# A change to a kernel

A Trainium2 kernel in Tile. Each change is traced through the code before it is run; then its result is given, and at the end why.

## The inputs

From the reference program:

~~~python
D_MODEL = 1024
BATCH = 1
SEQ = 256
DEPTH = 2
GRID_W = 64
CTX_LEN = 256
QBLOCK = 128
ROPE_BASE = 10000.0
EPS = 1e-6
RNN_WIDTH = D_MODEL
RNN_BLOCKS = 8
RNN_BLOCK_W = RNN_WIDTH // RNN_BLOCKS
CONV_W = 4
LRU_C = 8.0
MLA_HEADS = 16
MLA_Q_RANK = 3 * D_MODEL // 8
MLA_KV_RANK = D_MODEL // 4
MLA_NOPE = 64
MLA_ROPE = 32
MLA_V = 64
MLA_SCALE = (MLA_NOPE + MLA_ROPE) ** -0.5
DIFF_HEADS = 8
DIFF_HD = 64
DIFF_V = 2 * DIFF_HD
DIFF_SCALE = DIFF_HD ** -0.5
FFN_HIDDEN = -(-8 * D_MODEL // (3 * 256)) * 256
N_BRANCH = 3
IN_SPLITS = (RNN_WIDTH, RNN_WIDTH, MLA_Q_RANK, MLA_KV_RANK, MLA_ROPE,
             DIFF_HEADS * 2 * DIFF_HD, DIFF_HEADS * 2 * DIFF_HD, DIFF_HEADS * DIFF_V,
             N_BRANCH * D_MODEL)
IN_COLS = sum(IN_SPLITS)
kernel_name = "hybrid_rglru_mla_diffattn_dit_prefix"
~~~

The reference program's inputs, by name, type and shape:

~~~text
x: float32 [1, 256, 1024]
c: float32 [1, 1024]
ctx: float32 [1, 256, 1024]
c_ctx: float32 [1024]
w_mod: float32 [2, 1024, 6144]
b_mod: float32 [2, 6144]
norm1_g: float32 [2, 1024]
norm2_g: float32 [2, 1024]
w_in: float32 [2, 1024, 8864]
conv_w: float32 [2, 4, 1024]
conv_b: float32 [2, 1024]
lru_wa: float32 [2, 2, 8, 128, 128]
lru_ba: float32 [2, 2, 1024]
lru_wi: float32 [2, 2, 8, 128, 128]
lru_bi: float32 [2, 2, 1024]
lru_lambda: float32 [2, 2, 1024]
mla_qn_g: float32 [2, 384]
mla_w_uq: float32 [2, 384, 1536]
mla_kvn_g: float32 [2, 256]
mla_w_ukv: float32 [2, 256, 2048]
mla_q_g: float32 [2, 96]
mla_k_g: float32 [2, 96]
diff_q_g: float32 [2, 64]
diff_k_g: float32 [2, 64]
diff_lambda: float32 [2, 4, 64]
diff_subln_g: float32 [2, 128]
w_br_a: float32 [2, 1024, 1024]
w_br_b: float32 [2, 1024, 1024]
w_br_c: float32 [2, 1024, 1024]
w_out: float32 [2, 1024, 1024]
w_ffn_in: float32 [2, 1024, 5632]
w_ffn_out: float32 [2, 2816, 1024]
~~~

## The kernel

This version passes the check below. Parts that the changes do not touch are left out, as marked.

~~~python
import math
from collections import deque
from contextlib import ExitStack
import concourse.bass as bass
import concourse.tile as tile
from concourse import mybir
from concourse.masks import make_identity
from concourse._compat import with_exitstack
F32 = mybir.dt.float32
F32R = mybir.dt.float32r
I32 = mybir.dt.int32
AF = mybir.ActivationFunctionType
ALU = mybir.AluOpType
AX = mybir.AxisListType
PSUM = bass.MemoryType.PSUM
P = 128
D = 1024
KT = 8
SEQ = 256
CTX = 256
T = SEQ + CTX
LAYERS = 2
HID = 2816
FT = HID // P
GRID_W = 64
EPS = 1e-6
N1, N2, CW, CB, BA, BI, LA, QN, KVN, SUB, GQ, GK, BM = 0, 8, 16, 48, 56, 72, 88, 104, 107, 109, 110, 111, 112
NPRM = 160
RQ, RK, RDQ, RDK = 0, 32, 64, 128
NROW = 192
W_RX, W_RG, W_MG, W_DQ, W_DK, W_DV, W_BA, W_BB, W_BC, W_OUT, W_G, W_U = 0, 4, 8, 20, 24, 28, 32, 36, 40, 44, 48, 59
NPAIR = 70
MODT = [(0, s) for s in range(2, 6)] + [(1, s) for s in range(6)]
MODX = 3
WB = 3
PRE = (9000, 4500)
MLA_STEP = (2000, 2000)
DIFF_ROW = (3000, 2500)
DIFF_STEP = (3000, 4000)
RX_SHARE = (0.55, 0.65)
RG_SHARE = (1.0, 0.8)
PACE = (0.6, 1.6, 1.8)
WEIGHTS_FIRST = 90
NORMS_FIRST = 300
PAIR_FIRST = 2000
@with_exitstack
def tile_hybrid(ctx: ExitStack, tc: tile.TileContext, xt, cvec, cwide, prm, row, dlam, rope, wmod, wmod0, wmodt, wfm, wcq, wckv, wuq, wukv, wlru, wfo, out):
    nc = tc.nc
    V = nc.vector
    A = nc.scalar
    G = nc.gpsimd
    const = ctx.enter_context(tc.tile_pool(name="const", bufs=1))
    lay = ctx.enter_context(tc.tile_pool(name="lay", bufs=1))
    sm = ctx.enter_context(tc.tile_pool(name="sm", bufs=4))
    big = ctx.enter_context(tc.tile_pool(name="big", bufs=5))
    wp = ctx.enter_context(tc.tile_pool(name="wp", bufs=WB))
    dram = ctx.enter_context(tc.tile_pool(name="dram", bufs=1, space=bass.MemoryType.DRAM))
    nc.scalar.preload_act_table_set("natural_log_exp_and_others")
    cv = const.tile([P, KT, 2], F32, name="cv")
    nc.sync.dma_start(cv, cvec)
    x = big.tile([P, KT, T], F32, tag="big", name="x0")
# ... lines 62 to 64 left out
    for l in range(LAYERS):
        pt_ = const.tile([P, NPRM], F32, name=f"prm{l}")
        nc.sync.dma_start(pt_, prm[l])
        prmt.append(pt_)
        modt.append(const.tile([P, 6, 2, KT], F32, name=f"mod{l}"))
    pp = ctx.enter_context(tc.tile_pool(name="pp", bufs=1, space=PSUM, reuse_waits="tile"))
    def ps_mm(name):
        return pp.tile([P, 512], F32, tag="mm", name=name, bufs=3)
    def ps_tr(name):
        return pp.tile([P, 512], F32, tag="tr", name=name, bufs=2)
    spare, banks = [None], [None]
    def three_banks(stage):
        if spare[0] is not None:
            spare[0].close()
        spare[0] = ctx.enter_context(ExitStack())
        banks[0] = spare[0].enter_context(tc.tile_pool(name=stage, bufs=1, space=PSUM, reuse_waits="tile"))
    three_banks("sc")
    singles = [3]
    def ps_sc(name):
        return banks[0].tile([P, 512], F32, tag="sc", name=name, bufs=singles[0])
    turn = [0]
    five = [0]
    def ps_five(name):
        five[0] += 1
        return (ps_mm, ps_tr, ps_mm, ps_tr, ps_mm)[(five[0] - 1) % 5](name)
    def ps_any(name):
        turn[0] += 1
        return (ps_mm, ps_mm, ps_tr, ps_tr, ps_sc, ps_sc, ps_mm, ps_sc)[(turn[0] - 1) % 8](name)
    ident = const.tile([P, P], F32, name="ident")
    make_identity(nc, ident)
    ones = const.tile([P, P], F32, name="ones")
    V.memset(ones, 1.0)
    eps1 = const.tile([P, 1], F32, name="eps1")
    V.memset(eps1, EPS)
    def f(ap):
        return ap.bitcast(F32)
    def split(dH, dL, src, scale=None):
        if scale is None:
            return A.activation(dH, src, AF.Copy), V.tensor_tensor(out=dL, in0=src, in1=f(dH), op=ALU.subtract)
        else:
            A.activation(dH, src, AF.Copy, scale=scale)
            V.scalar_tensor_tensor(out=dL, in0=src, scalar=scale, in1=f(dH), op0=ALU.mult, op1=ALU.subtract)
# ... lines 107 to 111 left out
    def stage():
        ring["st"] = (ring["st"] + 1) % (WB + len(more["st"]))
        if ring["st"] < WB:
            return wp.tile([P, 1024], F32, tag="st", name="st")
        return more["st"][ring["st"] - WB]
    def wload(src, n=1024, now=True):
# ... lines 118 to 121 left out
        st = stage()
        nc.sync.dma_start(st[:, :n], src)
        ring["w"] = (ring["w"] + 1) % (WB + len(more["w"]))
        if ring["w"] < WB:
            H = wp.tile([P, 1024], F32R, tag="wh", name="wh")
            L = wp.tile([P, 1024], F32R, tag="wl", name="wl")
        else:
            H, L = more["w"][ring["w"] - WB]
# ... lines 130 to 141 left out
    def ahead(srcs):
        ready.extend([(str(src), *wload(src, n, False)) for src, n in srcs])
    slow = deque()
    pace = [0.0, 0.0]
    def slow_step(n):
        while n > 0 and slow:
            try:
                next(slow[0])
                n -= 1
            except StopIteration:
                slow.popleft()
    def mm3(ps, wH, wL, xH, xL, start, stop, skip=False):
        nc.tensor.matmul(ps, wH, xH, start=start, stop=False, skip_group_check=skip)
        nc.tensor.matmul(ps, wH, xL, start=False, stop=False, skip_group_check=skip)
        nc.tensor.matmul(ps, wL, xH, start=False, stop=stop, skip_group_check=skip)
    def rsqrt(ss, scale, eps, n, name, add=None, soon=False):
        v = sm.tile([P, n], F32, tag="rqv", name=name + "v", bufs=2)
        t = sm.tile([P, n], F32, tag="rqt", name=name + "t", bufs=2)
        y = sm.tile([P, n], F32, tag="rqy", name=name, bufs=8)
# ... lines 161 to 178 left out
    def issue_after(b, a):
        tc.add_manual_dep(b.ins, a.ins.name, mybir.DependencyInfo(mybir.DependencyClass.NoSync, mybir.DependencyReason.DATA), reason="one table for all")
    queue = deque()
    credit = [0.0]
    def fill(ns):
        credit[0] += ns
        while credit[0] > 0 and queue:
            try:
                credit[0] -= next(queue[0])
            except StopIteration:
                queue.popleft()
        if not queue:
            credit[0] = 0.0
    def flush():
        while queue:
            fill(1e6)
    def run(gen):
        for _ in gen:
            pass
    def mm_ns(n):
        return n / 2.4 + 2.5
    cth = const.tile([P, KT, 2], F32, name="cth")
# ... lines 201 to 203 left out
    cs = const.tile([P, KT, 32], F32, name="cs")
# ... lines 205 to 216 left out
        ms = mst()
# ... lines 218 to 226 left out
    def mod_vectors(wk, t_sq, soon, later):
        i0 = min(soon + later)
        cb = wk.tile([P, 2, D // 2], F32, tag="cb", name="cb", bufs=1)
        sums = wk.tile([P, len(soon + later), 2, 2, KT], F32, tag="sums", name="sums", bufs=1)
        def conds(h):
            nc.sync.dma_start(cb.rearrange("p v k -> p (v k)"), cwide[h])
            for v in range(2):
                tz = t_sq()
                A.activation(tz, cb[:, v, :], AF.Tanh, scale=0.5)
                V.scalar_tensor_tensor(out=cb[:, v, :], in0=tz, scalar=1.0, in1=cb[:, v, :], op0=ALU.add, op1=ALU.mult)
        def part(i, h):
            for t in range(KT):
                st = wk.tile([P, D // 2], F32, tag="ms", name="ms", bufs=2)
                nc.sync.dma_start(st, wmodt[i, h, t])
                junk = t_sq()
                for v, o in ((0, junk), (1, st)):
                    issue_after(V.scalar_tensor_tensor(out=o, in0=st, scalar=1.0, in1=cb[:, v, :], op0=ALU.mult, op1=ALU.mult, accum_out=sums[:, i - i0, h, v, t:t + 1]), low[0])
                yield 0
        def done(i):
            l, s = MODT[i]
            V.tensor_tensor(out=sums[:, i - i0, 0], in0=sums[:, i - i0, 0], in1=sums[:, i - i0, 1], op=ALU.add)
            b = prmt[l][:, BM + s * KT:BM + (s + 1) * KT].unsqueeze(1).to_broadcast([P, 2, KT])
            V.scalar_tensor_tensor(out=modt[l][:, s, :, :], in0=sums[:, i - i0, 0], scalar=0.5, in1=b, op0=ALU.mult, op1=ALU.add)
        conds(0)
        for i in soon:
            yield from part(i, 0)
        conds(1)
        for i in soon:
            yield from part(i, 1)
            done(i)
        for i in later:
            yield from part(i, 1)
        if later:
            conds(0)
        for i in later:
            yield from part(i, 0)
            done(i)
    def halves(TQ):
        return [(0, 0, SEQ)] + ([(1, SEQ, T)] if TQ == T else [])
    def norm_stats(TQ, ps, t_sq, *cuts):
        held = {}
        def sq(x, t, n=1):
            s = t_sq()[:, :n * TQ]
            i = A.activation(s.rearrange("p (n c) -> p n c", n=n), x[:, t:t + n, :TQ], AF.Square)
            if t == 0:
                first_sq[0] = i
            part = sum(t >= c for c in cuts)
            if part in held:
                V.tensor_tensor(out=s, in0=s, in1=held[part], op=ALU.add)
            held[part] = s
        def total(part):
            s = held.pop(part)
            n = s.shape[1] // TQ
            for i in range(n):
                nc.tensor.matmul(ps[:, :TQ], ones, s[:, i * TQ:(i + 1) * TQ], start=(part == 0 and i == 0), stop=(part == len(cuts) and i == n - 1), skip_group_check=True)
        return sq, total
    def norm_rstd(c0, c1, ps, rstd, switch=True):
        ln = A.activation(rstd[:, c0:c1], ps[:, c0:c1], AF.Ln, scale=1.0 / D, bias=eps1)
        if switch:
            both = nc.scalar.preload_act_table_set("natural_log_exp_and_others")
            issue_after(both, first_sq[0])
            issue_after(ln, both)
        A.activation(rstd[:, c0:c1], rstd[:, c0:c1], AF.Exp, scale=-0.5)
    def norm_gain(l, TQ, gcol, ssc):
        am = sm.tile([P, 2, KT], F32, tag="am", name="am", bufs=2)
        for v, c0, c1 in halves(TQ):
            V.scalar_tensor_tensor(out=am[:, v, :], in0=modt[l][:, ssc, v, :], scalar=1.0, in1=prmt[l][:, gcol:gcol + KT], op0=ALU.add, op1=ALU.mult)
        return am
    def norm_out(l, t, tokens, x, rstd, am, ssh, u, hH, hL):
        for v, c0, c1 in tokens:
            last_out[0] = V.scalar_tensor_tensor(out=u[:, c0:c1], in0=x[:, t, c0:c1], scalar=am[:, v, t:t + 1], in1=rstd[:, c0:c1], op0=ALU.mult, op1=ALU.mult)
        for v, c0, c1 in tokens:
            sh = modt[l][:, ssh, v, t:t + 1]
            last_h[0] = A.activation(hH[:, t, c0:c1], u[:, c0:c1], AF.Identity, bias=sh)
            V.scalar_tensor_tensor(out=hL[:, t, c0:c1], in0=u[:, c0:c1], scalar=sh, in1=f(hH[:, t, c0:c1]), op0=ALU.add, op1=ALU.subtract)
    def big_pair(name, TQ):
        if TQ == T:
            return [big.tile([P, KT, T], F32R, tag="big", name=name + c) for c in "HL"]
        b = big.tile([P, KT, 2, TQ], F32R, tag="big", name=name)
        return b[:, :, 0, :], b[:, :, 1, :]
    def fm_block(l, widx, i):
        return wfm[l, widx + i // 2, i % 2], 1024
    def gemm_fm(l, widx, npair, xH, xL, TQ, ps_, consume, k_first=False):
        one = 2 * TQ <= 512
        for p in range(npair):
# ... lines 312 to 316 left out
            for hf in range(2):
                H, L = wload(*fm_block(l, widx, 2 * p + hf))
                H = H.rearrange("p (k n) -> p k n", n=256)
                L = L.rearrange("p (k n) -> p k n", n=256)
# ... lines 321 to 332 left out
    def gemm_two(l, widx, xHL, consume):
        pss = [ps_any(f"ps{j}") for j in range(2)]
        for hf in range(2):
            H, L = wload(*fm_block(l, widx, hf))
            H = H.rearrange("p (k n) -> p k n", n=256)
            L = L.rearrange("p (k n) -> p k n", n=256)
# ... lines 339 to 345 left out
    def gemm_halves(l, widx, xH, xL, ps_, consume, k_first, then=None):
        pss = [ps_(f"ps{j}") for j in range(2)]
        W = []
        for hf in range(2):
            W.append([w_.rearrange("p (k n) -> p k n", n=256) for w_ in wload(*fm_block(l, widx, hf))])
        for v, c0, c1 in halves(T):
            order = [(j, k) for k in range(KT) for j in range(2)] if k_first else [(j, 4 * hf + kk) for hf in range(2) for j in range(2) for kk in range(4)]
            for j, k in order:
                H, L = W[k // 4]
                mm3(pss[j][:, c0:c1], H[:, k % 4, j * P:(j + 1) * P], L[:, k % 4, j * P:(j + 1) * P], xH[:, k, c0:c1], xL[:, k, c0:c1], v == 0 and k == 0, k == KT - 1, True)
                if k == KT - 1:
                    consume(v, c0, c1, j, pss[j])
            if then is not None:
                then(v, c0, c1)
    def gemm_tm(l, widx, xH, xL, toks, ps_, consume):
        pss = [ps_(f"pst{i}").rearrange("p (t n) -> p t n", t=2) for i in range(len(toks) // 2)]
        for hf in range(2):
            H, L = wload(wfm[l, widx, hf])
            H = H.rearrange("p (k n) -> p k n", n=256)
            L = L.rearrange("p (k n) -> p k n", n=256)
# ... lines 366 to 373 left out
    def layer_params(l, t_tmp, after):
        pm = prmt[l]
        lam_init = lam_inits[l]
        rw = lay.tile([P, NROW], F32, tag="rw", name="rw")
        nc.sync.dma_start(rw, row[l])
        def lt(shape, name):
            return lay.tile(shape, F32, tag=name, name=name)
# ... lines 381 to 383 left out
        for key, o, n, tc0, ts0 in (("q", RQ, 32, 0, 32), ("k", RK, 32, 0, 32), ("dq", RDQ, 64, 64, 128), ("dk", RDK, 64, 64, 128)):
            tb = lt([P, 2, 2, n], f"tab{key}")
            g = rw[:, o:o + n]
            gb = g.unsqueeze(1).to_broadcast([P, 2, n])
            V.tensor_tensor(out=tb[:, 0], in0=ropet[:, :, tc0:tc0 + n], in1=gb, op=ALU.mult)
            g2 = g.rearrange("p (i two) -> p i two", two=2)
            for e in range(2):
                V.tensor_tensor(
                    out=tb[:, 1].rearrange("p t (i two) -> p t i two", two=2)[:, :, :, e],
                    in0=ropet[:, :, ts0:ts0 + n].rearrange("p t (i two) -> p t i two", two=2)[:, :, :, e],
                    in1=g2[:, :, 1 - e].unsqueeze(1).to_broadcast([P, 2, n // 2]),
                    op=ALU.mult,
                )
            tabs[key] = tb
        gkk = lt([P, 1], "gkk")
        V.memset(gkk, 1.0)
        first = [V.tensor_tensor(out=gkk[0:64], in0=pm[0:64, GQ:GQ + 1], in1=pm[0:64, GK:GK + 1], op=ALU.mult)]
        gsub = lt([P, 1], "gsub")
        first.append(V.tensor_scalar(out=gsub, in0=pm[:, SUB:SUB + 1], scalar1=1.0 - lam_init, scalar2=None, op0=ALU.mult))
        dlr = t_tmp()
        nc.sync.dma_start(dlr[:, :256], dlam[l])
        r4 = dlr[:, :256].rearrange("p (a b d) -> p a b d", a=2, b=2)
        dl = r4[:, :, 0, :]
        V.tensor_tensor(out=dl, in0=dl, in1=r4[:, :, 1, :], op=ALU.mult)
        dls = lt([P, 2], "dls")
        V.tensor_reduce(out=dls, in_=dl, axis=AX.X, op=ALU.add)
        A.activation(dls, dls, AF.Exp)
        nlam = lt([P, 1], "nlam")
        V.tensor_tensor(out=nlam, in0=dls[:, 1:2], in1=dls[:, 0:1], op=ALU.subtract)
        V.tensor_scalar(out=nlam, in0=nlam, scalar1=lam_init, scalar2=None, op0=ALU.subtract)
        la = pm[:, LA:LA + 16]
        ax = lt([P, 16], "ax")
        first.append(V.tensor_scalar(out=ax, in0=la, scalar1=-1.0, scalar2=None, op0=ALU.mult))
        V.tensor_tensor(out=ax, in0=ax, in1=la, op=ALU.max)
        ey = lt([P, 16], "ey")
        A.activation(ey, ax, AF.Exp, scale=-1.0)
        sv = lt([P, 16], "sv")
        V.tensor_scalar(out=sv, in0=ey, scalar1=2.0, scalar2=None, op0=ALU.add)
        V.reciprocal(out=sv, in_=sv)
        V.tensor_tensor(out=sv, in0=sv, in1=ey, op=ALU.mult)
        s2 = lt([P, 16], "s2")
        V.tensor_tensor(out=s2, in0=sv, in1=sv, op=ALU.mult)
        po = lt([P, 16], "po")
        V.memset(po, 1.0 / 19)
        for n in range(17, 0, -2):
            V.tensor_tensor(out=po, in0=po, in1=s2, op=ALU.mult)
            V.tensor_scalar(out=po, in0=po, scalar1=1.0 / n, scalar2=None, op0=ALU.add)
        V.tensor_tensor(out=po, in0=po, in1=sv, op=ALU.mult)
        V.tensor_scalar(out=ax, in0=la, scalar1=-1.0, scalar2=0.0, op0=ALU.mult, op1=ALU.max)
        nsp = lt([P, 2, KT], "nsp")
        V.scalar_tensor_tensor(out=nsp.rearrange("p a b -> p (a b)"), in0=po, scalar=2.0, in1=ax, op0=ALU.mult, op1=ALU.add)
        V.tensor_scalar(out=nsp, in0=nsp, scalar1=-4.0, scalar2=None, op0=ALU.mult)
        hb = lt([P, 2, 2, KT], "hb")
        first.append(V.tensor_scalar(out=hb.rearrange("p a b c -> p (a b c)"), in0=pm[:, BA:BA + 32], scalar1=0.5, scalar2=None, op0=ALU.mult))
        for i in first:
            issue_after(i, after)
        return rw, tabs, gkk, gsub, nlam, nsp, hb
    xspill = dram.tile([P, KT, SEQ], F32, name="xspill")
    yspill = dram.tile([P, KT, T], F32, name="yspill")
    for l in range(LAYERS):
        last = l == LAYERS - 1
        TQ = SEQ if last else T
        qtoks = [0, 1] if last else [0, 1, 2, 3]
        nq = len(qtoks)
        alltoks = [0, 1, 2, 3]
        pm, md = prmt[l], modt[l]
        with ExitStack() as c1:
            wk = c1.enter_context(tc.tile_pool(name=f"wk{l}", bufs=2, reuse_waits="tile"))
            c2 = ExitStack()
            tk = c2.enter_context(tc.tile_pool(name=f"tk{l}", bufs=2, reuse_waits="tile"))
            def tmp(tag, bufs, shape=(P, 512), dt=F32, name=None):
                return wk.tile(list(shape), dt, tag=tag, name=name or tag, bufs=bufs)
            def t_tok(name):
                return tk.tile([P, 384], F32, tag="tok", name=name, bufs=8)
            def t_qk(name, dt=F32R):
                return tmp("qk", 6, dt=dt, name=name)
            def t_cq(name, dt=F32R):
                return tmp("cq", 10, dt=dt, name=name)
            def t_v(name, dt=F32R):
                return tmp("v", 6, dt=dt, name=name)
            def t_p(name):
                return tmp("p", 4, name=name)
            def t_pt(name, dt=F32R):
                return tmp("pt", 6, dt=dt, name=name)
            def t_sc():
                return tmp("sc", 2, name="scr")
            if l == 0:
                ps_n, rstd = ps_sc("ps_norm"), t_v("rstd", F32)
                sq, total = norm_stats(T, ps_n, lambda: t_p("sq"), 6)
                for t in range(KT):
                    sq(x, t)
                    if t in (5, 7):
                        total((t - 5) // 2)
                norm_rstd(0, T, ps_n, rstd, False)
                mstage = big.tile([P, 4, 1024], F32, tag="big", name="mstage")
                hH = big.tile([P, KT, T], F32R, tag="big", name="hH")
                hL = big.tile([P, KT, T], F32R, tag="big", name="hL")
            if last:
                room = big.tile([P, 4, 1024], F32R, tag="big", name="room")
                more["w"] = [(room[:, 0, :], room[:, 1, :]), (room[:, 2, :], room[:, 3, :])]
            acc = big.tile([P, KT, T], F32, tag="big", name="acc")
            if last:
                flat = acc.rearrange("p k t -> p (k t)")
                more["st"] = [flat[:, i * 1024:(i + 1) * 1024] for i in (2, 3)]
                acc = flat[:, :KT * TQ].rearrange("p (k t) -> p k t", k=KT)
            oH, oL = big_pair("o", TQ)
            def rope_tm(dst, src, tb, tt, H, n):
                c = tb[:, 0, tt, :].unsqueeze(1).to_broadcast([P, H, n])
                V.tensor_tensor(out=dst, in0=src, in1=c, op=ALU.mult)
                t2 = tk.tile([P, 256], F32, tag="rp", name="rp", bufs=1)
                t2v = t2[:, :H * n].rearrange("p (h d) -> p h d", h=H)
                for e in range(2):
                    V.tensor_tensor(
                        out=t2v.rearrange("p h (i two) -> p h i two", two=2)[:, :, :, e],
                        in0=src.rearrange("p h (i two) -> p h i two", two=2)[:, :, :, 1 - e],
                        in1=tb[:, 1, tt, :].rearrange("p (i two) -> p i two", two=2)[:, :, e].unsqueeze(1).to_broadcast([P, H, n // 2]),
                        op=ALU.mult,
                    )
                V.tensor_tensor(out=dst, in0=dst, in1=t2v, op=ALU.add)
            def softmax_raw(S, sc_ap, dst, total=None):
                st = sm.tile([P, 4], F32, tag="st4", name="st4", bufs=12)
                V.tensor_reduce(out=st[:, 0:1], in_=S, axis=AX.X, op=ALU.max, negate=True)
                V.tensor_tensor(out=st[:, 1:2], in0=st[:, 0:1], in1=sc_ap, op=ALU.mult)
                A.activation(dst, S, AF.Exp, scale=sc_ap, bias=st[:, 1:2], accum_out=st[:, 2:3] if total is None else total)
                if total is None:
                    V.reciprocal(out=st[:, 3:4], in_=st[:, 2:3])
                return st[:, 3:4]
            def probs_T(pl, pc, moved):
                res = {}
                for kts in ((2,), (3,), (0, 1)) if pc else ((2, 3), (0, 1)):
                    pt = ps_tr("ptr")
                    for o, kt in enumerate(kts):
                        for i, p_ in enumerate(pl):
                            nc.tensor.transpose(pt[:, o * 256 + i * P:o * 256 + (i + 1) * P], p_[:, kt * P:(kt + 1) * P], ident)
                    if len(kts) == 1:
                        for i, p_ in enumerate(pc):
                            nc.tensor.transpose(pt[:, 256 + i * P:256 + (i + 1) * P], p_[:, (kt - 2) * P:(kt - 1) * P], ident)
                    ps = moved(pt)
                    for o, kt in enumerate(kts):
                        n = 512 // len(kts)
                        res[kt] = [p_[:, o * n:(o + 1) * n] for p_ in ps], n
                return res
            def scores(qH, qL, kH, kL, tt, K):
                S = ps_sc("S")
                k0 = 0 if tt < 2 else SEQ
                n = T - k0
                mm3(S[:, :n], qH[K, tt * P:(tt + 1) * P], qL[K, tt * P:(tt + 1) * P], kH[K, k0:], kL[K, k0:], True, True)
                return S[:, :n]
            def scores2(qH, qL, kH, kL, tt):
                k0 = 0 if tt < 2 else SEQ
                n = T - k0
                both = banks[0].tile([P, 2, 512], F32, tag="S2", name="S", bufs=1)
                S = [both[:, m, :] for m in range(2)]
                tok = slice(tt * P, (tt + 1) * P)
                before = None
                for i, (q_, k_) in enumerate(((qH, kH), (qH, kL), (qL, kH))):
                    for m in range(2):
                        K = slice(64 * m, 64 * m + 64)
                        mm = nc.tensor.matmul(S[m][:, :n], q_[K, tok], k_[K, k0:], start=(i == 0), stop=(i == 2), tile_position=(64 * m, 0))
                        if before is not None:
                            issue_after(mm, before)
                        else:
                            tc.cur_priority -= PAIR_FIRST
                        before = mm
                tc.cur_priority += PAIR_FIRST
                return [s_[:, :n] for s_ in S]
            krr = lay.tile([P, 4, 32], F32, tag="krr", name="krr")
            sskr = lay.tile([P, 4], F32, tag="sskr", name="sskr")
            def low_rank(wsrc, n, nf, toks, gcol, pss, extra, res, by_half=False):
                nf_c, nt = nf * P, len(toks)
                W = []
# ... lines 555 to 563 left out
                ss = sm.tile([P, 4], F32, tag="lrss", name="lrss", bufs=2)
# ... lines 565 to 577 left out
                for i in range(nf):
                    pt = ps_tr("lrt")
                    for tt in toks:
                        nc.tensor.transpose(pt[:, tt * P:(tt + 1) * P], us[tt][:, i * P:(i + 1) * P], ident)
                    rH, rL = t_cq("rH"), t_cq("rL")
                    split(rH[:, :nt * P], rL[:, :nt * P], pt[:, :nt * P], scale=pm[:, gcol + i:gcol + i + 1])
                    res.append((rH, rL))
                    yield 4 * 109
            def kr_part(tt, u):
                kr = u[:, 256:288]
                scr = t_sc()
                A.activation(scr[:, :32], kr, AF.Square, accum_out=sskr[:, tt:tt + 1])
                if tt < 2:
                    rope_tm(krr[:, tt, :].unsqueeze(1), kr.unsqueeze(1), tabs["k"], tt, 1, 32)
                else:
                    V.tensor_tensor(out=krr[:, tt, :], in0=kr, in1=rw[:, RK:RK + 32], op=ALU.mult)
            mq, mk, mv, mqk, mpr, mpt, mo = {}, {}, {}, {}, {}, {}, {}
            def mla_uq(g):
                HA, LA_ = wload(wuq[l, g, :, 0:768], 768)
                HB, LB = wload(wuq[l, g, :, 768:1152], 384)
                wq = [(HA[:, 0:384], LA_[:, 0:384]), (HA[:, 384:768], LA_[:, 384:768]), (HB[:, :384], LB[:, :384])]
                ssq = sm.tile([P, 4, 4], F32, tag="ssq", name="ssq", bufs=2)
# ... lines 600 to 619 left out
            def mla_kv(pr):
                H, L = wload(wukv[l, pr // 2].rearrange("p (i n) -> p i n", i=2)[:, pr % 2, :], 512)
                H = H[:, :512].rearrange("p (k n) -> p k n", k=2)
                L = L[:, :512].rearrange("p (k n) -> p k n", k=2)
                v = t_v("v", F32)
                ssk = sm.tile([P, 4, 2], F32, tag="ssk", name="ssk", bufs=2)
# ... lines 626 to 642 left out
                V.tensor_tensor(out=ssk, in0=ssk, in1=sskr.unsqueeze(2).to_broadcast([P, 4, 2]), op=ALU.add)
                rk = rsqrt(ssk.rearrange("p a b -> p (a b)"), 1.0 / 96, EPS, 8, "rk", soon=True).rearrange("p (a b) -> p a b", b=2)
                yield 1
                for i, k_ in enumerate(kk):
                    r_ = rk[:, 2 * i:2 * i + 2, :].unsqueeze(3)
                    V.tensor_tensor(out=k_[:, :, :, 0:64], in0=k_[:, :, :, 0:64], in1=r_.to_broadcast([P, 2, 2, 64]), op=ALU.mult)
                    V.tensor_tensor(out=k_[:, :, :, 64:96], in0=krr[:, 2 * i:2 * i + 2, :].unsqueeze(2).to_broadcast([P, 2, 2, 32]), in1=r_.to_broadcast([P, 2, 2, 32]), op=ALU.mult)
# ... lines 650 to 663 left out
            def mla_sc(h):
                rq = mq[h // 4][1]
                pl, pc = [], []
                for tt in qtoks:
                    S = scores(*mqk[h], tt, slice(0, 96))
# ... lines 669 to 680 left out
            def mla_pt(h):
                def moved(pt):
                    pF = t_pt("pF", F32)
                    A.copy(pF, pt)
                    return (pF,)
                mpt[h] = probs_T(*mpr.pop(h), moved)
            def mla_pv(j):
                o = ps_sc("po")
                v = mv.pop(j)
                for i, kt in enumerate((2, 3, 0, 1)):
                    for e in range(2):
                        (p_,), n = mpt[2 * j + e][kt]
                        c = slice(64 * e, 64 * e + 64)
                        nc.tensor.matmul(o[c, :n], v[:, kt * P + 64 * e:kt * P + 64 * e + 64], p_, start=(i == 0), stop=(i == 3), tile_position=(0, 64 * e), skip_group_check=True)
                split(oH[:, j, :TQ], oL[:, j, :TQ], o[:, :TQ])
            def gate_acc(t, n, ps):
                A.activation(acc[:, t:t + n, :TQ], ps, AF.Tanh, scale=0.5)
            def proj_acc(t, n, ps):
                V.scalar_tensor_tensor(out=acc[:, t:t + n, :TQ], in0=acc[:, t:t + n, :TQ], scalar=1.0, in1=ps, op0=ALU.add, op1=ALU.mult)
# ... lines 700 to 702 left out
            if l == 0:
                am = sm.tile([P, 2, KT], F32, tag="am", name="am", bufs=2)
# ... lines 705 to 749 left out
            def diff_proj(hp):
# ... lines 751 to 763 left out
                def v_tm(tt0, ps):
                    for hh in range(2):
                        d = [w_[:, tt0 * P:(tt0 + 2) * P].rearrange("p (t c) -> p t c", t=2) for w_ in vv[hh]]
                        split(d[0], d[1], ps[:, :, hh * P:(hh + 1) * P])
                ssq = sm.tile([P, 4, 4], F32, tag="ssq", name="dssq", bufs=2)
                ssk = sm.tile([P, 4, 4], F32, tag="dssk", name="dssk", bufs=2)
# ... lines 770 to 773 left out
                yield from gemm_tm(l, W_DK + hp, hH, hL, alltoks, ps_mm, lambda tt0, ps: qk_tm(tt0, ps, ssk, kd, "dk", RDK))
                rk = rsqrt(ssk.rearrange("p a b -> p (a b)"), 1.0 / 64, EPS, 16, "drk", soon=True).rearrange("p (a b) -> p a b", b=4)
                yield 1
                for tt in range(4):
                    uv = kd[tt][:, :256].rearrange("p (h d) -> p h d", d=64)
                    V.tensor_tensor(out=uv, in0=uv, in1=rk[:, tt, :].unsqueeze(2).to_broadcast([P, 4, 64]), op=ALU.mult)
                dq_[hp], dk_[hp] = qd, kd
                yield 1
# ... lines 782 to 784 left out
            def need(hp, d):
                while hp not in d:
                    credit[0] = 0.0
                    fill(1)
# ... lines 789 to 802 left out
            def diff_sc(h, ns):
                s0 = sm.tile([P, 4], F32, tag="s0", name="s0", bufs=4)
# ... lines 805 to 809 left out
                for tt in qtoks:
# ... lines 811 to 814 left out
                    S = scores2(*qk, tt)
# ... lines 816 to 824 left out
                dpr[h] = (pl, [a for a, _ in pc])
            def diff_moved(pt):
                pH, pL = t_pt("pH"), t_pt("pL")
                split(pH, pL, pt)
                return pH, pL
            def diff_pv(h):
                o = ps_sc("po")
                (vH, vL), pT = dvv[h // 2][h % 2], dpt.pop(h)
                for i, kt in enumerate((2, 3, 0, 1)):
                    (pH, pL), n = pT[kt]
                    ks = slice(kt * P, (kt + 1) * P)
                    nc.tensor.matmul(o[:, :n], vH[:, ks], pH, start=(i == 0), stop=False, skip_group_check=True)
                    nc.tensor.matmul(o[:, :n], vH[:, ks], pL, start=False, stop=False, skip_group_check=True)
                    nc.tensor.matmul(o[:, :n], vL[:, ks], pH, start=False, stop=(i == 3), skip_group_check=True)
                u = t_cq("so", F32)
                A.activation(u[:, :TQ], o[:, :TQ], AF.Copy)
                pt = ps_tr("subt")
                for tt in qtoks:
                    nc.tensor.transpose(pt[:, tt * P:(tt + 1) * P], u[:, tt * P:(tt + 1) * P], ident)
                scr = t_sc()
                ss = sm.tile([P, 4], F32, tag="lrss", name="subss", bufs=2)
                for tt in qtoks:
                    A.activation(scr[:, tt * P:(tt + 1) * P], pt[:, tt * P:(tt + 1) * P], AF.Square, accum_out=ss[:, tt:tt + 1])
                s0 = ds0.pop(h)
                V.scalar_tensor_tensor(out=s0[:, :nq], in0=s0[:, :nq], scalar=EPS, in1=s0[:, :nq], op0=ALU.mult, op1=ALU.mult)
                rs = rsqrt(ss[:, :nq], 1.0 / P, None, nq, "subr", add=s0[:, :nq], soon=True)
                V.tensor_tensor(out=u[:, :TQ].rearrange("p (t d) -> p t d", d=P), in0=pt[:, :TQ].rearrange("p (t d) -> p t d", d=P), in1=rs.unsqueeze(2).to_broadcast([P, nq, P]), op=ALU.mult)
                dsub[h] = u
            def diff_sub(h):
                u = dsub.pop(h)
                pt = ps_tr("subt2")
                for tt in qtoks:
                    nc.tensor.transpose(pt[:, tt * P:(tt + 1) * P], u[:, tt * P:(tt + 1) * P], ident)
                split(oH[:, h, :TQ], oL[:, h, :TQ], pt[:, :TQ], scale=gsub)
            def gelu2(j, n, ps, ge):
                e = t_qk("ge", F32)[:, :n * TQ].rearrange("p (n c) -> p n c", n=n)
                A.activation(e, ps, AF.Square)
                V.scalar_tensor_tensor(out=e, in0=e, scalar=1.0 / 0.044715, in1=ps, op0=ALU.add, op1=ALU.mult)
                A.activation(e, e, AF.Tanh, scale=0.044715 * math.sqrt(2.0 / math.pi))
                V.scalar_tensor_tensor(out=e, in0=e, scalar=1.0, in1=ps, op0=ALU.add, op1=ALU.mult)
                for i in range(n):
                    ge[j + i] = e[:, i, :]
            def rnn_conv(t, ps, st):
                xr = ps
                if not last:
                    xr = t_p("xr")
                    A.activation(xr, ps, AF.Copy)
                xc = t_cq("xc", F32)
                xr3 = xr.rearrange("p (s t) -> p s t", s=2)
                xc3 = xc.rearrange("p (s t) -> p s t", s=2)
                w = [pm[:, CW + 8 * j + t:CW + 8 * j + t + 1] for j in range(4)]
                A.activation(xc, xr, AF.Identity, scale=w[2], bias=pm[:, CB + t:CB + t + 1])
                for j in (0, 1, 3):
                    o_ = j - 2
                    d0, d1 = max(0, -o_), SEQ - max(0, o_)
                    V.scalar_tensor_tensor(out=xc3[:, :, d0:d1], in0=xr3[:, :, d0 + o_:d1 + o_], scalar=w[j], in1=xc3[:, :, d0:d1], op0=ALU.mult, op1=ALU.add)
                xH, xL = t_qk("xH"), t_qk("xL")
                split(xH, xL, xc)
                st.append((t, xc, xH, xL))
            def halved(ap):
                return ap.rearrange("p (s t) -> p s t", s=2)
            def turned(ap, r):
                return halved(ap)[:, ::-1, :] if r == 0 else halved(ap)
            def rnn_rec(pair, H, L):
                four = []
                for t, xc, xH, xL in pair:
                    for r in range(2):
                        th = []
                        for z in range(2):
                            pg = ps_sc("pg")
                            mm3(pg, H[:, z, r, t % 2, :], L[:, z, r, t % 2, :], xH, xL, True, True)
                            tz = t_pt("tz", F32)
                            A.activation(tz, pg, AF.Tanh, scale=0.5, bias=hb[:, z, r, t:t + 1])
                            th.append(tz)
                        a, tn = t_cq("a", F32), th[0]
                        sp = nsp[:, r, t:t + 1]
                        A.activation(turned(a, r), halved(th[0]), AF.Exp, scale=sp, bias=sp)
                        A.activation(tn, th[0], AF.Tanh, scale=sp, bias=sp)
                        a2 = t_sc()
                        if last:
                            V.tensor_tensor(out=halved(a2), in0=turned(a, r), in1=turned(a, r), op=ALU.mult)
                        else:
                            A.activation(halved(a2), turned(a, r), AF.Square)
                        root = V.scalar_tensor_tensor(out=tn, in0=a2, scalar=1.0, in1=tn, op0=ALU.add, op1=ALU.mult)
                        g = xc if r else t_cq("g", F32)
                        V.scalar_tensor_tensor(out=g, in0=th[1], scalar=1.0, in1=xc, op0=ALU.add, op1=ALU.mult)
                        four.append((t, r, a, tn, g, th[1]))
                        yield 6 * mm_ns(T)
                for t, r, a, tn, g, b in four:
                    sq_ = A.activation(tn, tn, AF.Sqrt, scale=-0.25)
                    issue_after(sq_, root)
                issue_after(nc.scalar.preload_act_table_set("exp_and_others"), sq_)
                hs = {}
                for t, r, a, tn, g, b in four:
                    hh = t_v("hh", F32)
                    if r == 0:
                        V.tensor_tensor(out=turned(b, r), in0=halved(tn), in1=halved(g), op=ALU.mult)
                        V.tensor_tensor_scan(out=hh, data0=a, data1=b, initial=0.0, op0=ALU.mult, op1=ALU.add)
                        hs = hh
                    else:
                        V.tensor_tensor(out=tn, in0=tn, in1=g, op=ALU.mult)
                        V.tensor_tensor_scan(out=hh[:, ::-1], data0=a[:, ::-1], data1=tn[:, ::-1], initial=0.0, op0=ALU.mult, op1=ALU.add)
                        if last:
                            V.tensor_tensor(out=hh[:, :TQ], in0=hh[:, :TQ], in1=hs[:, SEQ:], op=ALU.add)
                        else:
                            V.tensor_tensor(out=halved(hh), in0=halved(hh), in1=turned(hs, 0), op=ALU.add)
                        st_y[t] = hh
            st_y = {}
            ps_r = [ps_mm]
            def rnn_rx(p, st):
                yield from gemm_fm(l, W_RX + p, 1, hH, hL, T, ps_r[0], lambda j, n, ps: rnn_conv(2 * p + j, ps[:, 0, :], st))
            def rnn_rg(p):
                H, L = wload(wlru[l, p])
                H = H.rearrange("p (z r n d) -> p z r n d", z=2, r=2, n=2)
                L = L.rearrange("p (z r n d) -> p z r n d", z=2, r=2, n=2)
                ge = {}
                yield from rnn_rec(rst[p], H, L)
                yield from gemm_fm(l, W_RG + p, 1, hH, hL, TQ, ps_r[0], lambda j, n, ps: gelu2(j, n, ps, ge))
                for j in range(2):
                    t = 2 * p + j
                    V.tensor_tensor(out=ge[j], in0=ge[j], in1=st_y[t][:, :TQ], op=ALU.mult)
                    nc.sync.dma_start(yspill[:, t, :TQ], ge[j])
            rst = [[] for _ in range(4)]
            gts = {}
            def branch_gate(mgi, p):
                def gate(j, n, ps):
                    gt = t_v("gt", F32)[:, :n * TQ].rearrange("p (n c) -> p n c", n=n)
                    gts[mgi, 2 * p + j] = gt
                    A.activation(gt, ps, AF.Tanh, scale=0.5)
                yield from gemm_fm(l, W_MG + mgi * 4 + p, 1, hH, hL, TQ, ps_r[0], gate)
            def branch_proj(widx, mgi, p, after=None):
                def proj(j, n, ps):
                    t = 2 * p + j
                    gt = gts.pop((mgi, t))
                    V.scalar_tensor_tensor(out=gt, in0=gt, scalar=1.0, in1=ps, op0=ALU.add, op1=ALU.mult)
                    V.tensor_tensor(out=acc[:, t:t + n, :TQ], in0=acc[:, t:t + n, :TQ], in1=gt, op=ALU.add)
                    if after is not None:
                        after(t + n - 1)
                yield from gemm_fm(l, widx + p, 1, oH, oL, TQ, ps_r[0], proj)
            three_banks(f"pair{l}")
            singles[0] = 1
            queue.append(diff_proj(0))
            need(0, dk_)
            run(gemm_fm(l, W_BB, 2, oH, oL, TQ, ps_mm, proj_acc))
            diff_prep(0)
            queue.append(gemm_fm(l, W_BB + 2, 2, oH, oL, TQ, ps_mm, lambda t, n, ps: proj_acc(4 + t, n, ps)))
            for i in range(10):
                if i % 2 == 0 and i < 6:
                    queue.append(diff_proj(i // 2 + 1))
                if i == 7:
                    queue.append(rnn_rx(0, rst[0]))
                    queue.append(branch_gate(2, 0))
                if i < 7:
                    diff_prep(i + 1)
                if 0 < i < 9:
                    dpt[i - 1] = probs_T(*dpr.pop(i - 1), diff_moved)
                if i < 8:
                    diff_sc(i, DIFF_ROW[l])
                if i > 1:
                    diff_sub(i - 2)
                if i < 6:
                    need((i + 2) // 2, dk_)
                if 0 < i < 9:
                    diff_pv(i - 1)
                fill(DIFF_STEP[l])
            flush()
            three_banks(f"single{l}")
            singles[0] = 3
            c2.close()
            if not last:
                mk_ = c1.enter_context(tc.tile_pool(name="mk", bufs=1, reuse_waits="tile"))
                slow.append(mod_vectors(mk_, lambda: mk_.tile([P, 512], F32, tag="junk", name="junk", bufs=1), list(range(MODX)), []))
                pace[0] = PACE[0]
            for p in range(4):
                if p == 1:
                    ps_r[0] = ps_five
                queue.append(branch_proj(W_BC, 2, p))
                queue.append(branch_gate(2, p + 1) if p < 3 else branch_gate(0, 0))
                if p < 3:
                    for ns in rnn_rx(p + 1, rst[p + 1]):
                        fill(ns * RX_SHARE[l])
                for ns in rnn_rg(p):
                    fill(ns * RG_SHARE[l])
            flush()
            for t in range(KT):
                y = t_cq("y", F32)
                nc.sync.dma_start(y[:, :TQ], yspill[:, t, :TQ])
                split(oH[:, t, :TQ], oL[:, t, :TQ], y[:, :TQ], scale=0.5)
            mm_ = {}
            def merged(t):
                if t % 2 == 1 and t > 1:
                    if not mm_:
                        mm_["H"], mm_["L"] = big_pair("m", TQ)
                    for t_ in (t - 3, t - 2) + ((t - 1, t) if t == KT - 1 else ()):
                        split(mm_["H"][:, t_, :TQ], mm_["L"][:, t_, :TQ], acc[:, t_, :TQ], scale=0.5)
            if not last:
                pace[0] = PACE[1]
            run(branch_gate(0, 1))
            for p in range(4):
                run(branch_proj(W_BA, 0, p, merged))
                if p < 2:
                    run(branch_gate(0, p + 2))
            ahead([fm_block(l, W_OUT, i) for i in range(2)])
            mH, mL = mm_["H"], mm_["L"]
            x = big.tile([P, KT, T], F32, tag="big", name="x1")
            for t in range(0, KT, 4):
                nc.sync.dma_start(x[:, t:t + 4, :TQ], (xspill if l else xt)[:, t:t + 4, :TQ])
            def resid(s, tokens=halves(TQ)):
                def go(t, n, ps):
                    for i in range(n):
                        for v, c0, c1_ in tokens:
                            V.scalar_tensor_tensor(out=x[:, t + i, c0:c1_], in0=ps[:, i, c0:c1_], scalar=md[:, s, v, t + i:t + i + 1], in1=x[:, t + i, c0:c1_], op0=ALU.mult, op1=ALU.add)
                return go
            ps_n, rstd = ps_sc("ps_norm"), t_cq("rstd", F32)
            sq, total = norm_stats(TQ, ps_n, lambda: t_p("sq"), 6)
            first = [fm_block(l, w_, i) for w_ in (W_G, W_U) for i in range(2)]
            na = 4 if last else 1
            def out_tile(t, n, ps):
                resid(2)(t, n, ps)
                sq(x, t, n)
            def normed(tokens):
                for t in range(KT):
                    norm_out(l, t, tokens, x, rstd, am, 3, t_p("u"), h2H, h2L)
                    if t == 1 and last:
                        hold.extend([last_h[0], last_out[0]])
                        ahead(first[na:])
            if last:
                for i, _ in enumerate(gemm_fm(l, W_OUT, 4, mH, mL, TQ, ps_mm, out_tile, True)):
                    if i == 18:
                        total(0)
                pace[0] = 0.0
                ahead(first[:na])
                total(1)
                norm_rstd(0, TQ, ps_n, rstd)
                am = norm_gain(l, TQ, N2, 4)
                h2 = big.tile([P, KT, 2, TQ], F32R, tag="big", name="h2")
                h2H, h2L = h2[:, :, 0, :], h2[:, :, 1, :]
                normed(halves(TQ))
            else:
                def half_tile(v, c0, c1_, j, ps):
                    if v == 0 and j == 0:
                        total(0)
                        ahead(first[:na])
                    tc.cur_priority -= NORMS_FIRST
                    resid(2, [(v, c0, c1_)])(6 + j, 1, ps.unsqueeze(1))
                    s_ = t_p("sq")[:, :SEQ]
                    A.activation(s_, x[:, 6 + j, c0:c1_], AF.Square)
                    nc.tensor.matmul(ps_n[:, c0:c1_], ones, s_, start=False, stop=(j == 1), skip_group_check=True)
                    tc.cur_priority += NORMS_FIRST
                def half_norm(v, c0, c1_):
                    tc.cur_priority -= NORMS_FIRST
                    norm_rstd(c0, c1_, ps_n, rstd, v == 0)
                    tc.cur_priority += NORMS_FIRST
                    normed([(v, c0, c1_)])
# ... lines 1079 to 1085 left out
        with ExitStack() as c1:
            wk = c1.enter_context(tc.tile_pool(name=f"fk{l}", bufs=4, reuse_waits="tile"))
            def t_f(tag, bufs):
                return wk.tile([P, 512], F32, tag=tag, name=tag, bufs=bufs)
# ... lines 1090 to 1095 left out
            if last:
                ab = big.tile([P, KT, 2, TQ], F32R, tag="big", name="a")
# ... lines 1098 to 1100 left out
            for j in range(FT):
                if j < KT:
                    aH[j], aL[j] = a0[:, j:j + 1, :TQ], a1[:, j:j + 1, :TQ]
                elif not last:
                    aH[j] = wk.tile([P, 1, T], F32R, tag="aH", name="aH", bufs=FT - KT)
                    aL[j] = wk.tile([P, 1, T], F32R, tag="aL", name="aL", bufs=FT - KT)
                elif j % 2 == 0:
                    tHL = wk.tile([P, 2, 2, TQ], F32R, tag="aHL", name="aHL", bufs=(FT - KT) // 2)
# ... lines 1109 to 1117 left out
            for p in range(FT // 2):
                gp = {}
                def act(j, n, ps):
                    th = t_f("th", 4)[:, :n * TQ].rearrange("p (n c) -> p n c", n=n)
                    A.activation(th, ps, AF.Tanh, scale=0.5)
                    V.scalar_tensor_tensor(out=th, in0=th, scalar=1.0, in1=ps, op0=ALU.add, op1=ALU.mult)
                    gp[j] = th
                def up(j, n, ps):
                    t = 2 * p + j
                    V.tensor_tensor(out=gp[j], in0=gp[j], in1=ps, op=ALU.mult)
                    split(*(both[t] if n == 2 else (aH[t], aL[t])), gp[j], scale=0.5)
                if last and p > 0:
                    sums = [t_f("sum", 4) for _ in range(2)]
                    def summed(s_, then):
                        def go(j, ps):
                            c = slice(j * SEQ, (j + 1) * SEQ)
                            A.activation(s_[:, c], ps[:, SEQ:], AF.Copy)
                            V.tensor_tensor(out=s_[:, c], in0=s_[:, c], in1=ps[:, :SEQ], op=ALU.add)
                            if j == 1:
                                then(0, 2, s_.rearrange("p (n c) -> p n c", n=2))
                        return go
# ... lines 1139 to 1152 left out
            for q in range(2):
# ... lines 1154 to 1156 left out
                W = []
                for c in range(FT // 2):
# ... lines 1159 to 1161 left out
                    def mms(c, j, c0, c1_, first, end):
                        H, L = W[c]
                        for kk in range(2):
                            k = 2 * c + kk
                            if last and q == 0:
                                nc.tensor.matmul(pss[j], H[:, kk, j * P:(j + 1) * P], aHL[k], start=(k == 0), stop=False, skip_group_check=True)
                                nc.tensor.matmul(pss[j][:, :SEQ], L[:, kk, j * P:(j + 1) * P], aHL[k][:, :SEQ], start=False, stop=(k == FT - 1), skip_group_check=True)
                                continue
                            mm3(pss[j][:, c0:c1_], H[:, kk, j * P:(j + 1) * P], L[:, kk, j * P:(j + 1) * P], aH[k][:, 0, c0:c1_], aL[k][:, 0, c0:c1_], first and k == 0, end and k == FT - 1, by_half)
# ... lines 1171 to 1188 left out
                hH = big.tile([P, KT, T], F32R, tag="big", name="hH")
                hL = big.tile([P, KT, T], F32R, tag="big", name="hL")
                for v, c0, c1_ in halves(T):
# ... lines 1192 to 1210 left out
                    for t in range(KT):
                        norm_out(l + 1, t, [(v, c0, c1_)], x, rstd, am, 0, t_f("th", 4), hH, hL)
                for t in range(KT):
                    nc.sync.dma_start(xspill[:, t, :SEQ], x[:, t, :SEQ])
def _pack(inputs):
# ... lines 1216 to 1218 left out
    def cols(a, n):
        return np.ascontiguousarray(a.reshape(n, P).T)
    def pairs(w):
        K, N = w.shape
        return w.reshape(2, 4, P, N // 256, 256).transpose(3, 0, 2, 1, 4).reshape(N // 256, 2, P, 1024)
# ... lines 1224 to 1228 left out
        def pad(v):
            return np.concatenate([v, np.zeros(P - v.shape[0], f32)])[:, None]
# ... lines 1231 to 1240 left out
        wfm.append(np.concatenate([pairs(s) for s in (
            seg[0], seg[1], seg[8], seg[5], seg[6], seg[7], g["w_br_a"][l], g["w_br_b"][l], g["w_br_c"][l], g["w_out"][l],
            g["w_ffn_in"][l][:, :HID], g["w_ffn_in"][l][:, HID:])], 0))
# ... lines 1244 to 1257 left out
    def tables(rot):
        n = rot // 4
        freqs = np.power(f32(10000.0), -np.arange(n, dtype=f32) / f32(n)).astype(f32)
        t = np.arange(SEQ)
        ang = np.concatenate([(t // GRID_W).astype(f32)[:, None] * freqs, (t % GRID_W).astype(f32)[:, None] * freqs], 1).astype(f32)
        c, s = np.cos(ang).astype(f32), np.sin(ang).astype(f32)
        return np.repeat(c, 2, 1), np.stack([-s, s], 2).reshape(SEQ, rot)
# ... lines 1265 to 1267 left out
_INS = ["xt", "cvec", "cwide", "prm", "row", "dlam", "rope", "wmod", "wmod0", "wmodt", "wfm", "wcq", "wckv", "wuq", "wukv", "wlru", "wfo"]
def kernel(**inputs):
# ... lines 1270 to 1274 left out
    args = [nc.dram_tensor(n, arrays[n].shape, mybir.dt.from_np(arrays[n].dtype), kind="ExternalInput").ap() for n in _INS]
    args.append(nc.dram_tensor("out", (P, KT, SEQ), F32, kind="ExternalOutput").ap())
# ... lines 1277 to 1282 left out
~~~

## The check

Each version is built for the chip and then run in the instruction-level simulator with its race detector on. The run must end, and the outputs must be finite and agree with the reference within bounds. A version can fail by a data race, a semaphore race, a deadlock, NaN or inf, wrong values, a read of memory that it has not written, or a refusal by the build. The simulator fills memory that was never written with NaN and refuses most reads of bytes that still belong to an earlier tile. Tile gives a tile its slot at its first write; tiles of one tag take their slots in the order in which the code first writes them, while other ready work may be reordered; a deadlock over slots is found when the kernel is built.

## Change 1, to the kernel above

~~~diff
--- before.py
+++ after.py
@@ -908,16 +908,17 @@
                         root = V.scalar_tensor_tensor(out=tn, in0=a2, scalar=1.0, in1=tn, op0=ALU.add, op1=ALU.mult)
                         g = xc if r else t_cq("g", F32)
                         V.scalar_tensor_tensor(out=g, in0=th[1], scalar=1.0, in1=xc, op0=ALU.add, op1=ALU.mult)
-                        four.append((t, r, a, tn, g, th[1]))
+                        four.append((t, r, a, tn, g))
                         yield 6 * mm_ns(T)
-                for t, r, a, tn, g, b in four:
+                for t, r, a, tn, g in four:
                     sq_ = A.activation(tn, tn, AF.Sqrt, scale=-0.25)
                     issue_after(sq_, root)
                 issue_after(nc.scalar.preload_act_table_set("exp_and_others"), sq_)
                 hs = {}
-                for t, r, a, tn, g, b in four:
+                for t, r, a, tn, g in four:
                     hh = t_v("hh", F32)
                     if r == 0:
+                        b = rk.tile([P, T], F32, tag="fb", name="fb", bufs=1)
                         V.tensor_tensor(out=turned(b, r), in0=halved(tn), in1=halved(g), op=ALU.mult)
                         V.tensor_tensor_scan(out=hh, data0=a, data1=b, initial=0.0, op0=ALU.mult, op1=ALU.add)
                         hs = hh
@@ -991,6 +992,7 @@
             three_banks(f"single{l}")
             singles[0] = 3
             c2.close()
+            rk = c1.enter_context(tc.tile_pool(name=f"rk{l}", bufs=1, reuse_waits="tile"))
             if not last:
                 mk_ = c1.enter_context(tc.tile_pool(name="mk", bufs=1, reuse_waits="tile"))
                 slow.append(mod_vectors(mk_, lambda: mk_.tile([P, 512], F32, tag="junk", name="junk", bufs=1), list(range(MODX)), []))
~~~

### Trace

1. Hunks in order.
 - `four.append((t, r, a, tn, g))`: the tuple loses `th[1]`, a tile of tag "pt" (6 slots).
 - The two `for ... in four` headers unpack five names.
 - In the `r == 0` arm, `b = rk.tile([P, T], F32, tag="fb", name="fb", bufs=1)`: a 2 KiB per partition SBUF tile with one slot. The product writes it and the scan reads it.
 - After `c2.close()`, a pool `rk{l}` is opened in `c1`, before `mk`. No PSUM bank or explicit semaphore is touched.

2. Does every name resolve? Both loops unpack five fields from five-field tuples. `b` is used only in the `r == 0` arm; the `else` arm uses `tn`, `g`, `a`, `hs`. `rnn_rec` never assigns `rk`, so it takes the enclosing one. `mla_kv` and `diff_proj` each assign their own local `rk = rsqrt(...)`, so neither is disturbed. `rnn_rec` is reached only from `rnn_rg(p)`, first iterated in `for p in range(4)`, after the pool line. The earlier queued `rnn_rx(0, rst[0])` reaches only `rnn_conv`. In layer 1 `rk` is rebound before its first `rnn_rg`. Resolved.

3. Are all bytes the scan reads written? `turned(b, 0)` is `halved(b)[:, ::-1, :]`, shape [128, 2, 256] with the halves swapped. It covers columns 256..511 and then 0..255, all 512. The scan reads `data1=b`, [128, 512]. The old target, a `t_pt("tz", F32)` tile, had the same shape and dtype, so the values and their positions are the same. `hs[:, SEQ:]` in the last layer and `turned(hs, 0)` in the first see unchanged contents.

4. Are the operands legal? The product has SBUF inputs `tn` and `g`, and an SBUF output. All start at partition 0, so the Trainium skill's VectorE page on two SBUF inputs starting in different quadrants does not bite. The scan's operands are also fp32 in SBUF at partition 0.

5. Is there room? The closed `tk` pool held at least "tok" 8 × 384 × 4 = 12288 bytes and "rp" 1024 bytes, 13312 in all. Into that space in layer 0 go `rk0` at 2048 bytes and `mk`: "cb" 2 × 512 × 4 = 4096, "sums" 3 × 2 × 2 × 8 × 4 = 384, "ms" 2 × 2048 = 4096, "junk" 2048, totalling 10624. The sum is 12672, below 13312 by 640. In layer 1 only 2048 is added. `wk` was opened before `tk`, and the pools opened since then are PSUM pools, so the freed space is the top of the stack. Lines 1079 to 1085 are left out and are not guessed at.

6. Can the reused `tk` bytes still be live? `flush()` drains the queue before `c2.close()`, so all tracing of `diff_proj` precedes it. Any wait that `reuse_waits="tile"` adds is on code traced earlier, which cannot depend on `fb`.

7. Can one slot of "fb" deadlock? `four` is (t0,0), (t0,1), (t1,0), (t1,1). First trip: product into `fb`, then the scan into `hh`. Third trip: the new `fb` waits until the t0 scan has read the old one. That scan needs `a`, `b` and an `hh` slot of tag "v". The t1 scan already first-writes its own `hh` after t0's by tag order, so delaying the t1 product until after the t0 scan adds no backward edge toward the t0 scan. Middle pair p=1 and last pair p=3: the first `fb` waits for the previous pair's t1 scan, whose result feeds the traced-earlier `ge[j]` product. No circle.

8. What of tag "pt"? A call first-writes eight `tz` tiles in six slots. Before, the four `th[0]` and the two forward `th[1]` stayed live, six tiles, so the eighth needed the scans or products to free one. Now each `th[1]` ends at `in0=th[1]` in the `g` instruction. At most four `th[0]` and one `th[1]` need be live. Pressure falls. The t1 `tn` is freed after the t1 product, hence after the t0 scan, which does not need the eighth "pt" tile: its inputs come from trip one and from square roots ordered after `root`, and `root` reads `tn` and `a2`, not the eighth tile.

9. Is product-to-scan ordered? Both are on VectorE, and the skill's VectorE page warns that its drain does not make a same-engine read-after-write safe. `fb` is an ordinary pool tile outside any critical section, so its write, read and slot reuse are tracked and given semaphores.

10. Weighing: nothing found leads to a failure. The riskiest access is the second write of the single `fb` slot while the prior scan could still be reading; tile release after `V.tensor_tensor_scan(out=hh, data0=a, data1=b, ...)` closes it. The remaining doubt is the 640-byte margin against unseen lines. The forecast is a pass.

Verdict before the run: it passes the check (chance of passing: 94 in 100).

### Result

The version passed the check. It also gave the right result on a Trainium2 chip.

## Why change 1 passed

A near version deadlocked:

~~~text
DeadlockException: Deadlock detected!
Tile tz_7162 (needed by I-7163, InstActivation from kernel.py::897) is waiting for a slot of tag 'pt' of pool 'wk0' (bufs=5); all of that tag's slots are held by tz_7089, tz_7095, tz_7109, tz_7142, tz_7148.
Tile pg_7516 (needed by I-7517, InstMatmult from kernel.py::154) is waiting for a slot of tag 'sc' of pool 'single0' (bufs=3); all of that tag's slots are held by pg_7158, pg_7164, pg_7510.
Tile ps0_7602 (needed by I-7610, InstMatmult from kernel.py::154) is waiting for a slot of tag 'mm' of pool 'pp' (bufs=3); all of that tag's slots are held by ps0_7177, ps0_7373, ps1_7178.
[cut]
~~~

From that version to this one:

~~~diff
--- before.py
+++ after.py
@@ -465,5 +465,5 @@
                 return tmp("p", 4, name=name)
             def t_pt(name, dt=F32R):
-                return tmp("pt", 5, dt=dt, name=name)
+                return tmp("pt", 6, dt=dt, name=name)
             def t_sc():
                 return tmp("sc", 2, name="scr")
@@ -909,14 +909,15 @@
                         g = xc if r else t_cq("g", F32)
                         V.scalar_tensor_tensor(out=g, in0=th[1], scalar=1.0, in1=xc, op0=ALU.add, op1=ALU.mult)
-                        four.append((t, r, a, tn, g, th[1]))
+                        four.append((t, r, a, tn, g))
                         yield 6 * mm_ns(T)
-                for t, r, a, tn, g, b in four:
+                for t, r, a, tn, g in four:
                     sq_ = A.activation(tn, tn, AF.Sqrt, scale=-0.25)
                     issue_after(sq_, root)
                 issue_after(nc.scalar.preload_act_table_set("exp_and_others"), sq_)
                 hs = {}
-                for t, r, a, tn, g, b in four:
+                for t, r, a, tn, g in four:
                     hh = t_v("hh", F32)
                     if r == 0:
+                        b = rk.tile([P, T], F32, tag="fb", name="fb", bufs=1)
                         V.tensor_tensor(out=turned(b, r), in0=halved(tn), in1=halved(g), op=ALU.mult)
                         V.tensor_tensor_scan(out=hh, data0=a, data1=b, initial=0.0, op0=ALU.mult, op1=ALU.add)
@@ -992,4 +993,5 @@
             singles[0] = 3
             c2.close()
+            rk = c1.enter_context(tc.tile_pool(name=f"rk{l}", bufs=1, reuse_waits="tile"))
             if not last:
                 mk_ = c1.enter_context(tc.tile_pool(name="mk", bufs=1, reuse_waits="tile"))
~~~

The near version is short of one slot of tag "pt"; the kernel before change 1 already had six. Every square root in the second loop carries `issue_after(sq_, root)`, and by then `root` is the one of the last trip (t1, reverse). No forward product can run before that trip's `th[0]` is written.

In the near version `four.append((t, r, a, tn, g, th[1]))` keeps each forward `th[1]` as the later product's target. After three trips five tiles are live: three `th[0]` and two forward `th[1]`. These are likely tz_7089, tz_7095, tz_7109, tz_7142 and tz_7148. The waiting tz_7162 is then likely the last trip's `th[0]`. With five slots nothing frees one until the square roots, which wait for `root`, which needs tz_7162.

Here `return tmp("pt", 6, dt=dt, name=name)` gives that tile a sixth slot. Separately, `b = rk.tile([P, T], F32, tag="fb", name="fb", bufs=1)` ends each `th[1]` at its `g` instruction, so at most four `th[0]` and one `th[1]` need be live. By that count five slots would also do (not run). The single "fb" slot adds no circle: the first scan needs nothing that waits for the second "fb" tile.

The deciding rule, that a slot returns only after the tile's last access, is Tile's; the message shows all five slots held.

The trace in hindsight. Step 8 decided it: six live "pt" tiles before, five after, with `root` reading `tn` and `a2` only; both counts hold on recounting eight `tz` tiles per call. Step 7's single "fb" slot also holds. Step 5's sums recount to 13312, 10624 and 12672 bytes, leaving 640. It left lines 1079 to 1085 open; the pass settles that space doubt, and the chip run gave the right result. The trace did not spell out that all four square roots wait for the last trip's `root`, which is what makes a shortage at the seventh tile fatal, as the near version showed.

To carry over. When a loop's tiles stay live into a second loop gated on the first loop's last instruction, count the slots held when that last trip allocates what the gate needs. Moving one target to its own single-slot tag, where there is room for it, adds no circle if no access to the tile needs anything that waits for the next tile of that tag.
